# A change to a kernel

A Trainium2 kernel in Tile for eight cores. Each change is traced through the code before it is run; then its result is given, and at the end why.

## The inputs

From the reference program:

~~~python
D_MODEL = 2048
BATCH = 1
SEQ = 256
DEPTH = 1
BRANCH_W = D_MODEL // 2
N_BRANCHES = 3
CONV_A_WIDTH = 31
ATT_PATTERNS = ((128, 1), (512, 4), (2048, 16))
ATT_GROUPS = len(ATT_PATTERNS)
ATT_HEADS = 8
ATT_HEAD_DIM = BRANCH_W // ATT_HEADS
ATT_W = ATT_GROUPS * ATT_HEADS * ATT_HEAD_DIM
ATT_BLOCK = 128
CONV_C_WIDTH = 3
OFF_Q = 2 * BRANCH_W
OFF_K = OFF_Q + ATT_W
OFF_V = OFF_K + ATT_W
OFF_C = OFF_V + ATT_W
OFF_G = OFF_C + 3 * BRANCH_W
N_IN = OFF_G + N_BRANCHES * D_MODEL
MOE_EXPERTS = 64
MOE_TOPK = 8
MOE_GROUPS = 8
MOE_TOPK_GROUPS = 4
MOE_FFN = D_MODEL // 8
MOE_SHARED_FFN = MOE_FFN
MOE_ROUTED_SCALE = 2.5
MOE_BLOCK = 128
LN_EPS = 1e-5
NEG_INF = -1e30
kernel_name = "hybrid_gated_conformer_dilated_shortconv_moe"
_drawn_inputs = setup_float32
def setup_float32(seed: int = 0) -> dict:
    key = jax.random.key(0)
    ks = jax.random.split(key, 21)
    L, D, F = DEPTH, D_MODEL, MOE_FFN
    beta = (8.0 * DEPTH) ** -0.25
    def nrm(k, shape, scale):
        return jax.random.normal(k, shape, jnp.float32) * scale
    return {
        "x": nrm(ks[0], (BATCH, SEQ, D), 1.0),
        "w_in": nrm(ks[1], (L, D, N_IN), D ** -0.5),
        "conv_a_w": nrm(ks[2], (L, CONV_A_WIDTH, BRANCH_W), CONV_A_WIDTH ** -0.5),
        "conv_a_b": nrm(ks[3], (L, BRANCH_W), 0.01),
        "ln_a_g": 1.0 + nrm(ks[4], (L, BRANCH_W), 0.01),
        "ln_a_b": nrm(ks[5], (L, BRANCH_W), 0.01),
        "conv_c_w": nrm(ks[6], (L, CONV_C_WIDTH, BRANCH_W), CONV_C_WIDTH ** -0.5),
        "w_branch": nrm(ks[7], (L, N_BRANCHES, BRANCH_W, D), BRANCH_W ** -0.5),
        "w_out": nrm(ks[8], (L, D, D), D ** -0.5 * beta),
        "ln1_g": 1.0 + nrm(ks[9], (L, D), 0.01),
        "ln1_b": nrm(ks[10], (L, D), 0.01),
        "router_w": nrm(ks[11], (L, D, MOE_EXPERTS), D ** -0.5),
        "router_bias": nrm(ks[12], (L, MOE_EXPERTS), 0.01),
        "w_gate": nrm(ks[13], (L, MOE_EXPERTS, D, F), D ** -0.5),
        "w_up": nrm(ks[14], (L, MOE_EXPERTS, D, F), D ** -0.5),
        "w_down": nrm(ks[15], (L, MOE_EXPERTS, F, D), F ** -0.5 * beta),
        "ws_gate": nrm(ks[16], (L, D, MOE_SHARED_FFN), D ** -0.5),
        "ws_up": nrm(ks[17], (L, D, MOE_SHARED_FFN), D ** -0.5),
        "ws_down": nrm(ks[18], (L, MOE_SHARED_FFN, D), MOE_SHARED_FFN ** -0.5 * beta),
        "ln2_g": 1.0 + nrm(ks[19], (L, D), 0.01),
        "ln2_b": nrm(ks[20], (L, D), 0.01),
    }
def setup_float32(seed=0):
    import zlib
    import numpy as np
    out = dict(_drawn_inputs(seed))
    spreads = {}
    factors = {'conv_a_b': 3.419, 'ln_a_g': 4.488, 'ln_a_b': 10.77, 'ln2_g': 33.893, 'ln2_b': 33.377}
    for name, (base, spread) in spreads.items():
        noise = np.random.default_rng([zlib.crc32(name.encode()), seed]).standard_normal(out[name].shape)
        drawn = base * np.exp(spread * noise) if base else spread * noise
        out[name] = __import__('jax').numpy.asarray(drawn.astype(out[name].dtype))
    for name, factor in factors.items():
        out[name] = (out[name] * factor).astype(out[name].dtype)
    return out
def setup_inputs():
    return {k: jnp.asarray(v).astype(jnp.bfloat16) for k, v in setup_float32(0).items()}
~~~

## The kernel

This version passes the check below. Parts that the changes do not touch are left out, as marked.

~~~python
import math
import ml_dtypes
import numpy as np
import concourse.bass as bass
import concourse.tile as tile
from concourse import mybir
BF = mybir.dt.bfloat16
F32 = mybir.dt.float32
I32 = mybir.dt.int32
ACT = mybir.ActivationFunctionType
ALU = mybir.AluOpType
AX = mybir.AxisListType
SH = ("core_a", "core_b", "hbm")
ALPHA = 2.0 ** 0.25
EPS = 1e-5
OFF_G = 14336
DEPTH = 4
def input_shard_spec():
    return {
        "conv_a_w": (None, None, SH),
        "conv_a_b": (None, SH),
        "ln_a_g": (None, SH),
# ... lines 23 to 29 left out
    }
def _const_bf():
    c = np.zeros((128, 12, 128), np.float32)
    c[:, 0] = np.eye(128)
# ... lines 34 to 42 left out
    return c.reshape(128, 1536).astype(ml_dtypes.bfloat16)
def _const_f32():
    c = np.zeros((128, 4, 128), np.float32)
    c[:, 0] = np.eye(128)
    p = np.arange(128)
    c[:, 1] = (p[:, None] % 16 == p[None, :] % 16) / 2048.0
    c[:, 3, 0] = 512 + p
    c[:, 3, 1] = 640 + p
    c[:, 2] = 1.0
    return c.reshape(128, 512)
def _tab():
    e0 = [0, 1, 11, 12, 13, 2, 5, 18]
    e1 = [8, 3, 6, 9, 4, 7, 10, 19]
    t = np.zeros((8, 4), np.int32)
    t[:, 0] = e0
    t[:, 1] = e1
    t[7, 2] = 1
    return t
def kernel(tc, ins, outs):
# ... lines 62 to 65 left out
    cbf_d = nc.inline_tensor(_const_bf(), name="cbf")
# ... lines 67 to 69 left out
    with ExitStack() as es:
        pool = lambda name, bufs, **kw: es.enter_context(tc.tile_pool(name=name, bufs=bufs, **kw))
        cst = pool("cst", 1)
        ring = pool("ring", 20)
        wk = pool("wk", 1)
        psum = pool("ps", 4, space=bass.MemoryType.PSUM)
        def gu(shape, dt=F32):
            return psum.tile(shape, dt, name="gu", tag="gu", bufs=4)
        def keep_warm(n):
            p = psum.tile([128, 512], F32, name="ps", tag="ps")
            for _ in range(n):
                nc.tensor.matmul(p[:], ident, cbf[:, 8:12, :].rearrange("p a b -> p (a b)"), start=True, stop=True)
        def ps(shape, dt=F32, **kw):
            return psum.tile(shape, dt, name="ps", tag="ps", **kw)
        X0 = cst.tile([128, 8, 256], BF, name="X0")
        X1 = cst.tile([128, 8, 2, 256], BF, name="X1")
        G8 = cst.tile([128, 8, 4], F32, name="G8")
        AC = [cst.tile([128, 8, 256], BF, name=f"AC{n}") for n in range(3)]
        RS = cst.tile([128, 2, 8, 256], BF, name="RS")
        HF = cst.tile([128, 4096], BF, name="HF")
        HA = HF[:].rearrange("p (t m c) -> p m t c", m=8, t=2)
        W2 = cst.tile([128, 2, 8], F32, name="W2")
        Z = cst.tile([128, 16, 256], BF, name="Z")
        nc.gpsimd.memset(Z[:], 0.0)
        MX = Z[:].rearrange("p a b -> p (a b)")
        cbf = cst.tile([128, 12, 128], BF, name="cbf")
        cbf_v = cbf_d[:, :].rearrange("p (a b) -> p a b", a=12)
        nc.scalar.dma_start(out=cbf[:, 0:1, :], in_=cbf_v[:, 0:1, :])
        xn = wk.tile([128, 2, 2048], BF, name="xn", tag="xn")
# ... lines 99 to 103 left out
        cf = cst.tile([128, 4, 128], F32, name="cf")
        ident = cbf[:, 0, :]
# ... lines 106 to 110 left out
        SYNC = mybir.DependencyInfo(mybir.DependencyClass.Sync, mybir.DependencyReason.DATA)
        def wdma(dst, src):
            d = nc.sync.dma_start(out=dst, in_=src)
            if gate[0] is not None:
                tc.add_manual_dep(d.ins, gate[0].name, SYNC)
                gate[0] = None
            if len(wq) >= depth[0]:
                tc.add_manual_dep(d.ins, wq[-depth[0]].name, SYNC)
            wq.append(d.ins)
        def wload(src, shape):
            t = ring.tile([128, 2048], BF, name="w", tag="w")
            v = t[:]
            if len(shape) == 2:
                v = v.rearrange("p (a b) -> p a b", b=shape[1])
            h = shape[0] // 2
            for a in range(2):
                wdma(v[:, a * h:a * h + h], src[:, a * h:a * h + h])
            return v
        win_k = w_in.rearrange("(k p) c -> p k c", p=128)
        def win_piece(col):
            return [wload(win_k[:, 8 * h:8 * h + 8, bass.ds(col, 256)], (8, 256)) for h in range(2)]
        pieces = [win_piece(blk0 * 1024 + 256 * j) for j in range(4)]
# ... lines 133 to 138 left out
        kr = lambda nm, e: ins[nm][0, e].rearrange("(k p) f -> p k f", p=128)
        wg, wu, wd = [], [], []
        def load_gu(e):
            wg.append([wload(kr("w_gate", e)[:, 8 * h:8 * h + 8], (8, 256)) for h in range(2)])
            wu.append([wload(kr("w_up", e)[:, 8 * h:8 * h + 8], (8, 256)) for h in range(2)])
        def load_down(hh):
            wd.append([[wload(ins["w_down"][0, 4 * hh + 2 * g:4 * hh + 2 * g + 2, :, 512 * q:512 * q + 512].rearrange("e (f p) d -> p (e f) d", p=128), (4, 512))
                        for g in range(2)] for q in range(4)])
        wsg = [wload(ins["ws_gate"][0].rearrange("(k p) f -> p k f", p=128)[:, 8 * h:8 * h + 8], (8, 256)) for h in range(2)]
        wsu = [wload(ins["ws_up"][0].rearrange("(k p) f -> p k f", p=128)[:, 8 * h:8 * h + 8], (8, 256)) for h in range(2)]
        wsd = [wload(ins["ws_down"][0, 128 * j:128 * j + 128, :], (2048,)) for j in range(2)]
        ET = mybir.EngineType
        order = es.enter_context(tc.manual_schedule(engines={ET.PE, ET.Activation, ET.DVE, ET.Pool}))
        is7v = nc.vector.value_load(tab_d[bass.ds(pid, 1), 2:3], min_val=0, max_val=1)
        is7a = nc.scalar.value_load(tab_d[bass.ds(pid, 1), 2:3], min_val=0, max_val=1)
        warm = cst.tile([1, 2], F32, name="warm")
        nc.vector.memset(warm[:], 0.0)
        nc.scalar.activation(warm[:, 0:1], warm[:, 1:2], ACT.Tanh)
        xT = wk.tile([128, 16, 256], BF, name="xT", tag="xT")
# ... lines 158 to 164 left out
        rows = cst.tile([37, 128], BF, name="rows")
# ... lines 166 to 172 left out
        lnp = cst.tile([128, 4, 256], BF, name="lnp")
        for j, nm in enumerate(("ln1_g", "ln1_b", "ln2_g", "ln2_b")):
            nc.scalar.dma_start(out=lnp[:, j, :],
                                in_=ins[nm][0].rearrange("(q o c) -> q o c", q=8, o=1).broadcast_to([8, 16, 256]))
        xs = cst.tile([128, 2, 256], BF, name="xs")
        for t in range(2):
            nc.scalar.dma_start(out=xs[:, t, :], in_=x[bass.ds(pid * 32 + 16 * t, 16), :].rearrange("i (q c) -> q i c", q=8))
        rwb = cst.tile([128, 16, 64], BF, name="rwb")
        nc.scalar.dma_start(out=rwb[:], in_=ins["router_w"][0].rearrange("(k p) e -> p k e", p=128))
        rbias = cst.tile([32, 64], BF, name="rbias")
        nc.scalar.dma_start(out=rbias[:], in_=ins["router_bias"][:, :].broadcast_to([32, 64]))
        def proj_half(p, pc, t):
            for k in range(16):
                nc.tensor.matmul(p[:, t, :], pc[k // 8][:, k % 8, 128 * t:128 * t + 128], xT[:, k, :],
                                 start=(k == 0), stop=(k == 15))
        def proj_piece(pc):
            p = gu([128, 2, 256])
            for t in range(2):
                for k in range(16):
                    nc.tensor.matmul(p[:, t, :], pc[k // 8][:, k % 8, 128 * t:128 * t + 128], xT[:, k, :],
                                     start=(k == 0), stop=(k == 15))
            return p
        groups = [list(range(8))]
        shared = [X0, X1, G8, *AC, RS, HF, W2]
        with tc.collective(replica_groups=groups, shared_outs=[s[:] for s in shared], sems=30) as cc:
            sems = list(cc.sems)
            def bcast(dst, src, **kw):
                s = sems.pop()
                inc = cc.remote_dma_broadcast_einops(dst, src, remote_sem=s, **kw)
                cc.wait_inc(s, inc, acquire=[dst])
            def evac(j, p):
                for t in range(2):
                    T = 2 * j + t
                    d = (T % 2) * 8 + T // 2 - T
                    pos = T + (is7v if j < 4 else is7a) * d if d else T
                    (nc.vector.tensor_copy if j < 4 else nc.scalar.copy)(Z[:, bass.ds(pos, 1), :], p[:, t:t + 1, :])
            G = [wk.tile([128, 2, 256], F32, name=f"G{n}", tag="G", bufs=3) for n in range(3)]
            act = [wk.tile([128, 256], BF, name=f"act{n}") for n in range(3)]
            F = lambda shape, nm, **kw: wk.tile(shape, F32, name=nm, **kw)
            for j in range(4):
                evac(j, proj_piece(pieces[j]))
                if j == 0:
                    pp = ps([128, 64], BF)
                    nc.tensor.transpose(pp[:, 0:37], rows[:, :], ident[0:37, 0:37])
                    prm = cst.tile([128, 37], F32, name="prm")
# ... lines 218 to 221 left out
            for j in range(4, 8):
                evac(j, proj_piece(pieces[j]))
                if j == 4:
# ... lines 225 to 232 left out
                    NG = 5
# ... lines 234 to 266 left out
            Q = [X0[:, 5, :], X1[:, 1, 1, :], X1[:, 4, 1, :]]
            K = [X0[:, 6, :], X1[:, 2, 1, :], X1[:, 5, 1, :]]
            V = [X1[:, 0, 1, :], X1[:, 3, 1, :], X1[:, 6, 1, :]]
            scale = 128.0 ** -0.5
            S_ = [ps([128, 4, 128]), ps([128, 4, 128]), ps([128, 4, 128])]
# ... lines 272 to 278 left out
            vt = wk.tile([128, 3, 2, 128], BF, name="vt")
# ... lines 280 to 285 left out
            P = [wk.tile([128, 6, 128], BF, name=f"P{qt}", tag=f"P{qt}") for qt in range(2)]
            SV = [[(S_[0][:, 0:3, :], slice(0, 3))], [(S_[1][:], slice(0, 4)), (S_[2][:, 0:2, :], slice(4, 6))]]
# ... lines 288 to 325 left out
            bcast(AC[0][:], act[0][:], repeat="R p f -> S p R f")
            def branch(n):
                p = ps([128, 2, 256])
                for dtl in range(2):
                    for r in range(8):
                        nc.tensor.matmul(p[:, dtl, :], wb[n][:, r, 128 * dtl:128 * dtl + 128], AC[n][:, r, :], start=(r == 0), stop=(r == 7))
                return p
            mg = F([128, 2, 256], "mg", tag="mg")
            mt = F([128, 2, 256], "mt", tag="mt")
            PT = [wk.tile([128, 6, 128], BF, name=f"PT{qt}") for qt in range(2)]
# ... lines 336 to 357 left out
            mT = wk.tile([128, 2, 2, 128], BF, name="mT")
            for dtl in range(2):
                r_ = lambda a: a.rearrange("p (s t i) -> p t s i", t=2, i=16)
                nc.vector.tensor_tensor(mT[:, dtl].rearrange("p t (s i) -> p t s i", i=16), r_(mg[:, dtl]), r_(mt[:, dtl]), ALU.add)
            def rs_chunk(q, t):
                bcast(RS[32 * q:32 * q + 32, t], MX[:, 512 * (2 * q + t):512 * (2 * q + t + 1)], rearrange="R (S i) (m c) -> S (m i) R c", sizes=dict(i=16, c=256))
            for q in range(4):
# ... lines 365 to 385 left out
            def layer_norm(ts, base, base_scale, gi, outs_, warm=0):
                n = len(ts)
                pacc = ps([128, n, 256])
                for r in range(8):
                    nc.tensor.matmul(pacc[:], ident, RS[:, ts[0]:ts[0] + n, r, :], start=(r == 0), stop=(r == 7))
                if warm:
                    keep_warm(6)
                y = F([128, 2, 256], "y", tag="y")
                sq = F([128, 2, 256], "sq", tag="sq")
                s2 = F([128, 4], "s2", tag="s2")
                for t in range(n):
                    nc.vector.scalar_tensor_tensor(y[:, t], base[:, ts[t]], base_scale, pacc[:, t], ALU.mult, ALU.add, accum_out=s2[:, t:t + 1])
                    nc.scalar.activation(sq[:, t], y[:, t], ACT.Square, accum_out=s2[:, n + t:n + t + 1])
                pstat = ps([128, 4])
                nc.tensor.matmul(pstat[:, 0:2 * n], blkones, s2[:, 0:2 * n], start=True, stop=True)
                if warm:
                    keep_warm(8)
                m3 = F([128, 8], "m3", tag="m3")
                nc.vector.tensor_copy(m3[:, 0:2 * n], pstat[:, 0:2 * n])
                nc.vector.tensor_tensor(m3[:, 4:4 + n], m3[:, 0:n], m3[:, 0:n], ALU.mult)
                nc.vector.scalar_tensor_tensor(m3[:, 4:4 + n], m3[:, n:2 * n], EPS, m3[:, 4:4 + n], ALU.add, ALU.subtract)
                nc.gpsimd.tensor_tensor(m3[:, 6:6 + n], m3[:, 4:4 + n], nhalf[:, 0:n], ALU.pow)
                for t in range(n):
                    nc.vector.scalar_tensor_tensor(y[:, t], y[:, t], m3[:, t:t + 1], lnp[:, gi, :], ALU.subtract, ALU.mult)
                for o in outs_:
                    for t in range(n):
                        nc.vector.scalar_tensor_tensor(o[:, t], y[:, t], m3[:, 6 + t:7 + t], lnp[:, gi + 1, :], ALU.mult, ALU.add)
            hf = cst.tile([128, 2, 256], F32, name="hf")
            hb = cst.tile([128, 2, 256], BF, name="hb")
            layer_norm([0, 1], xs, ALPHA, 0, [hb, hf], warm=1)
            for t in range(2):
                bcast(HF[:, 2048 * t:2048 * t + 2048], hb[:, t, :], repeat="R (m i) c -> S (R i) (m c)", sizes=dict(i=16))
            apd = wk.tile([128, 2, 2, 240], BF, name="apd", tag="mt")
            nc.gpsimd.memset(apd[:], 0.0)
            hl = wk.tile([128, 2, 256], BF, name="hl")
            nc.vector.tensor_tensor(hl[:], hf[:], hb[:], ALU.subtract)
            hT2 = []
            for nm, src in (("h", hb), ("l", hl)):
                pht = ps([128, 4, 128], BF)
                for j in range(4):
                    nc.tensor.transpose(pht[:, j, :], src[:, j // 2, 128 * (j % 2):128 * (j % 2) + 128], ident)
                t_ = wk.tile([128, 2, 8, 2, 16], BF, name=f"hT{nm}")
# ... lines 428 to 434 left out
            R = lambda shape, nm: wk.tile(shape, F32, name=nm)
            SENT = -1e30
# ... lines 437 to 447 left out
            SENT = -1e30
# ... lines 449 to 466 left out
            sa = wk.tile([128, 2, 32], BF, name="sa")
# ... lines 468 to 481 left out
            nc.vector.reciprocal(ws[:], ws[:])
            gate[0] = nc.vector.tensor_scalar(wt[:], wt[:], ws[:, 0:1], 2.5, ALU.mult, ALU.mult).ins
            bcast(W2[:], wt[:], rearrange="R (t i) (S e) -> S (R i) t e", sizes=dict(t=2, e=8))
            load_gu(2)
            load_gu(3)
            load_down(0)
            for e in range(4, 8):
                load_gu(e)
            load_down(1)
            tri_ones = cbf[:, 8:10, :].rearrange("p a b -> p (a b)")
            zero_tri = cbf[:, 7:9, :].rearrange("p a b -> p (a b)")
            ones = cbf[:, 9, :]
            tri = cbf[:, 8, :]
            iota = cbf[:, 10:12, :].rearrange("p a b -> p (a b)")
            selb = wk.tile([128, 2, 8], BF, name="selb")
            nc.vector.tensor_scalar(selb[:], W2[:], 0.0, None, ALU.is_gt)
            ppos = ps([128, 3, 8])
            nc.tensor.matmul(ppos[:, 2, :], ones, selb[:, 0, :], start=True, stop=False)
            nc.tensor.matmul(ppos[:, 2, :], ones, selb[:, 1, :], start=False, stop=True)
            nc.tensor.matmul(ppos[:, 0, :], tri, selb[:, 0, :], start=True, stop=True)
            nc.tensor.matmul(ppos[:, 1, :], ones, selb[:, 0, :], start=True, stop=False)
            nc.tensor.matmul(ppos[:, 1, :], tri, selb[:, 1, :], start=False, stop=True)
            cnt = wk.tile([1, 8], I32, name="cnt")
            nc.vector.tensor_scalar(cnt[:], ppos[0:1, 2, :], 1.0, None, ALU.max)
            posm = wk.tile([128, 2, 8], F32, name="posm")
            nc.vector.tensor_scalar(posm[:], ppos[:, 0:2, :], -512.0, None, ALU.add)
            w2h = wk.tile([128, 2, 8], BF, name="w2h")
            w2l = wk.tile([128, 2, 8], BF, name="w2l")
            nc.vector.tensor_copy(w2h[:], W2[:])
            nc.vector.tensor_tensor(w2l[:], W2[:], w2h[:], ALU.subtract)
            engs = {"pe": nc.tensor, "act": nc.scalar, "dve": nc.vector}
            shp1, shp2 = {}, {}
            _, ns = nc.values_load_multi_w_load_instructions(
                cnt[0:1, 0:8], engines=[ET.PE, ET.Activation, ET.DVE], min_val=1, max_val=256,
                skip_runtime_bounds_check_because="a count of the 256 tokens, raised to at least 1")
            for nm, eng in engs.items():
                for e in range(8):
                    (shp1 if nm == "pe" else shp2)[nm, e] = eng.shape_register(e)
                for e in range(0, 8, 4):
                    if nm == "pe":
                        eng.move_shape([shp1[nm, e + i] for i in range(4)], [[(1, ns[e + i])] for i in range(4)])
                    else:
                        eng.move_shape([shp2[nm, e + i] for i in range(4)], [[(1, ns[e + i]), (256, 2)] for i in range(4)])
            AS = X1
            XT, SEL, SELT, AT = {}, {}, {}, {}
            def out_chunk(dst, p, i):
                (nc.vector.tensor_copy if i % 2 else nc.scalar.copy)(dst, p)
            shs = None
            WS, WSL, EG = {}, {}, {}
            def prep_sel(e):
                sel = SEL[e] = wk.tile([128, 2, 256], BF, name="sel", tag="sel", bufs=4)
                eng = nc.vector if e < 2 else nc.gpsimd
                for t in range(2):
                    eng.tensor_scalar(sel[:, t, :], iota, posm[:, t, e:e + 1], None, ALU.is_equal)
            def prep(e):
                sel = SEL[e]
                p = ps([128, 2, 256], BF)
                for sb in range(2):
                    for t in range(2):
                        nc.tensor.transpose(p[:, sb, 128 * t:128 * t + 128], sel[:, t, 128 * sb:128 * sb + 128], ident)
                st_ = SELT[e] = wk.tile([128, 2, 256], BF, name="selt", tag="selt", bufs=4)
                nc.scalar.copy(st_[:], p[:])
                pw = ps([128, 2])
                for sb in range(2):
                    for m, (t, w_) in enumerate(((0, w2h), (1, w2h), (0, w2l), (1, w2l))):
                        nc.tensor.matmul(pw[:, sb:sb + 1], sel[:, t, 128 * sb:128 * sb + 128], w_[:, t, e:e + 1], start=(m == 0), stop=(m == 3))
                wsl = WSL[e] = wk.tile([128, 2], F32, name="wsl", tag="wsl", bufs=4)
                nc.scalar.copy(wsl[:], pw[:])
            def stage_a(e):
                sel = SEL[e]
                xt = XT[e] = wk.tile([128, 16, 256], BF, name="xt", tag="xT" if e % 2 else "xn")
                sr = shp1["pe", e]
                for kk in range(8):
                    pg_ = ps([128, 2, 256])
                    for j in range(2):
                        k = 2 * kk + j
                        for t in range(2):
                            nc.tensor.matmul(pg_[:, j, :].shape_from_register(sr), HA[:, k // 2, t, 128 * (k % 2):128 * (k % 2) + 128],
                                             sel[:, t, :].shape_from_register(sr), start=(t == 0), stop=(t == 1))
                    if kk % 2:
                        q_ = shp2["dve", e]
                        nc.vector.tensor_copy(xt[:, 2 * kk:2 * kk + 2, :].shape_from_register(q_), pg_[:].shape_from_register(q_))
                    else:
                        q_ = shp2["act", e]
                        nc.scalar.activation(xt[:, 2 * kk:2 * kk + 2, :].shape_from_register(q_), pg_[:].shape_from_register(q_), ACT.Copy)
            def stage_b(e, o):
                g_ = gub[e % 2 + o]
                xt = XT[e]
                sr = shp1["pe", e]
                ww = wu[e] if o else wg[e]
                for ft in range(2):
                    for k in range(16):
                        nc.tensor.matmul(g_[:, ft, :].shape_from_register(sr), ww[k // 8][:, k % 8, 128 * ft:128 * ft + 128],
                                         xt[:, k, :].shape_from_register(sr), start=(k == 0), stop=(k == 15))
                if o == 0:
                    eg = EG[e] = wk.tile([128, 2, 256], F32, name="eg", tag="ca")
                    nc.scalar.activation(eg[:], g_[:], ACT.Tanh, scale=0.5)
                    nc.vector.scalar_tensor_tensor(eg[:], eg[:], 1.0, g_[:], ALU.add, ALU.mult)
                else:
                    ea = AT[e] = wk.tile([128, 2, 256], BF, name="ea", tag="ea", bufs=2)
                    nc.vector.scalar_tensor_tensor(ea[:], EG[e][:], 0.5, g_[:], ALU.mult, ALU.mult)
            def stage_c1(e):
                ea = AT[e]
                wsl = WSL[e]
                pt = ps([128, 2, 256], BF)
                for sb in range(2):
                    for f in range(2):
                        nc.tensor.transpose(pt[:, sb, 128 * f:128 * f + 128], ea[:, f, 128 * sb:128 * sb + 128], ident)
                asl = WS[e] = wk.tile([128, 2, 256], BF, name="asl", tag="asl", bufs=2)
                for sb in range(2):
                    nc.scalar.activation(asl[:, sb, :], pt[:, sb, :], ACT.Copy, scale=wsl[:, sb:sb + 1])
            def stage_c2(e):
                asl = WS[e]
                pas = ps([128, 2, 256])
                for f in range(2):
                    for sb in range(2):
                        nc.tensor.matmul(pas[:, f, :], asl[:, sb, 128 * f:128 * f + 128], SELT[e][:, sb, :], start=(sb == 0), stop=(sb == 1))
                nc.vector.tensor_copy(AS[:, e], pas[:])
            def shared_down():
                shp = ps([128, 2, 256])
                for t in range(2):
                    for q in range(8):
                        for f in range(2):
                            nc.tensor.matmul(shp[:, t, :], apd[:, f, t, 112 - 16 * q:240 - 16 * q], wsd[f][:, 256 * q:256 * q + 256],
                                             start=(q == 0 and f == 0), stop=(q == 7 and f == 1))
                nonlocal shs
                shs = wk.tile([128, 2, 256], F32, name="shs", tag="P0")
                nc.vector.scalar_tensor_tensor(shs[:], hf[:], ALPHA, shp[:], ALU.mult, ALU.add)
            def down_chunk(hh, q, t):
                p = ps([128, 512])
                for m in range(8):
                    nc.tensor.matmul(p[:], AS[:, 4 * hh + m // 2, m % 2, 128 * t:128 * t + 128], wd[hh][q][m // 4][:, m % 4, :], start=(m == 0), stop=(m == 7))
                d = MX[:, 512 * (2 * q + t):512 * (2 * q + t + 1)]
                if hh == 0:
                    out_chunk(d, p[:], t)
                else:
                    nc.vector.tensor_tensor(d, p[:], d, ALU.add)
                    bcast(RS[32 * q:32 * q + 32, t], d, rearrange="R (S i) (m c) -> S (m i) R c", sizes=dict(i=16, c=256))
            def finish(t):
                ob = wk.tile([128, 1, 256], BF, name="ob", tag="ob", bufs=2)
                layer_norm([t], shs, 1.0, 2, [ob])
                bcast(HF[:, 2048 * t:2048 * t + 2048], ob[:, 0, :], repeat="R (m i) c -> S (R i) (m c)", sizes=dict(i=16))
            for e in range(4):
                prep_sel(e)
            stage_a(0)
            prep(0)
            prep(1)
            for e in range(8):
                if e + 1 < 8 and e != 4:
                    stage_a(e + 1)
                stage_b(e, 0)
                if e >= 1 and e != 4:
                    stage_c1(e - 1)
                if e + 2 < 8:
                    prep(e + 2)
                stage_b(e, 2)
                if e >= 1 and e != 4:
                    stage_c2(e - 1)
                    if e + 3 < 8:
                        prep_sel(e + 3)
                if e == 4:
                    prep_sel(7)
                if e == 0:
                    shared_down()
                if e % 4 == 3:
                    stage_c1(e)
                    if e == 3:
                        stage_a(5)
                    stage_c2(e)
                    if e == 3:
                        for q in range(4):
                            for t in range(2):
                                down_chunk(0, q, t)
            for t in range(2):
                for q in range(4):
                    down_chunk(1, q, t)
                    if t == 1 and q == 2:
                        finish(0)
            keep_warm(12)
            finish(1)
        orow = out[0].rearrange("(r t i) d -> t r i d", t=2, i=16)
        for t in range(2):
            nc.sync.dma_start(out=orow[t], in_=HF[:, 2048 * t:2048 * t + 2048])
~~~

## The check

Each version is built for the chip and then run in the instruction-level simulator with its race detector on. The run must end, and the outputs must be finite and agree with the reference within bounds. A version can fail by a data race, a semaphore race, a deadlock, NaN or inf, wrong values, a read of memory that it has not written, or a refusal by the build. The simulator fills memory that was never written with NaN and refuses most reads of bytes that still belong to an earlier tile. Tile gives a tile its slot at its first write; tiles of one tag take their slots in the order in which the code first writes them, while other ready work may be reordered; a deadlock over slots is found when the kernel is built.

## Change 1, to the kernel above

~~~diff
--- before.py
+++ after.py
@@ -141,9 +141,11 @@
         def load_gu(e):
             wg.append([wload(kr("w_gate", e)[:, 8 * h:8 * h + 8], (8, 256)) for h in range(2)])
             wu.append([wload(kr("w_up", e)[:, 8 * h:8 * h + 8], (8, 256)) for h in range(2)])
-        def load_down(hh):
-            wd.append([[wload(ins["w_down"][0, 4 * hh + 2 * g:4 * hh + 2 * g + 2, :, 512 * q:512 * q + 512].rearrange("e (f p) d -> p (e f) d", p=128), (4, 512))
-                        for g in range(2)] for q in range(4)])
+        def load_down(q):
+            t = {}
+            for g in range(3, -1, -1):
+                t[g] = wload(ins["w_down"][0, 2 * g:2 * g + 2, :, 512 * q:512 * q + 512].rearrange("e (f p) d -> p (e f) d", p=128), (4, 512))
+            wd.append(t)
         wsg = [wload(ins["ws_gate"][0].rearrange("(k p) f -> p k f", p=128)[:, 8 * h:8 * h + 8], (8, 256)) for h in range(2)]
         wsu = [wload(ins["ws_up"][0].rearrange("(k p) f -> p k f", p=128)[:, 8 * h:8 * h + 8], (8, 256)) for h in range(2)]
         wsd = [wload(ins["ws_down"][0, 128 * j:128 * j + 128, :], (2048,)) for j in range(2)]
@@ -385,16 +387,18 @@
             nc.vector.memset(nhalf[:], -0.5)
             def layer_norm(ts, base, base_scale, gi, outs_, warm=0):
                 n = len(ts)
-                pacc = ps([128, n, 256])
-                for r in range(8):
-                    nc.tensor.matmul(pacc[:], ident, RS[:, ts[0]:ts[0] + n, r, :], start=(r == 0), stop=(r == 7))
+                pacc = []
+                for t in ts:
+                    pacc.append(ps([128, 256]))
+                    for r in range(8):
+                        nc.tensor.matmul(pacc[-1][:], ident, RS[:, t, r, :], start=(r == 0), stop=(r == 7))
                 if warm:
                     keep_warm(6)
                 y = F([128, 2, 256], "y", tag="y")
                 sq = F([128, 2, 256], "sq", tag="sq")
                 s2 = F([128, 4], "s2", tag="s2")
                 for t in range(n):
-                    nc.vector.scalar_tensor_tensor(y[:, t], base[:, ts[t]], base_scale, pacc[:, t], ALU.mult, ALU.add, accum_out=s2[:, t:t + 1])
+                    nc.vector.scalar_tensor_tensor(y[:, t], base[:, ts[t]], base_scale, pacc[t][:], ALU.mult, ALU.add, accum_out=s2[:, t:t + 1])
                     nc.scalar.activation(sq[:, t], y[:, t], ACT.Square, accum_out=s2[:, n + t:n + t + 1])
                 pstat = ps([128, 4])
                 nc.tensor.matmul(pstat[:, 0:2 * n], blkones, s2[:, 0:2 * n], start=True, stop=True)
@@ -417,6 +421,9 @@
                 bcast(HF[:, 2048 * t:2048 * t + 2048], hb[:, t, :], repeat="R (m i) c -> S (R i) (m c)", sizes=dict(i=16))
             apd = wk.tile([128, 2, 2, 240], BF, name="apd", tag="mt")
             nc.gpsimd.memset(apd[:], 0.0)
+            nc.gpsimd.memset(Z[:], 0.0)
+            SW = wk.tile([128, 2, 768], BF, name="SW")
+            nc.gpsimd.memset(SW[:], 0.0)
             hl = wk.tile([128, 2, 256], BF, name="hl")
             nc.vector.tensor_tensor(hl[:], hf[:], hb[:], ALU.subtract)
             hT2 = []
@@ -482,17 +489,19 @@
             nc.vector.reciprocal(ws[:], ws[:])
             gate[0] = nc.vector.tensor_scalar(wt[:], wt[:], ws[:, 0:1], 2.5, ALU.mult, ALU.mult).ins
             bcast(W2[:], wt[:], rearrange="R (t i) (S e) -> S (R i) t e", sizes=dict(t=2, e=8))
-            load_gu(2)
-            load_gu(3)
-            load_down(0)
-            for e in range(4, 8):
+            for e in range(2, 8):
                 load_gu(e)
-            load_down(1)
-            tri_ones = cbf[:, 8:10, :].rearrange("p a b -> p (a b)")
-            zero_tri = cbf[:, 7:9, :].rearrange("p a b -> p (a b)")
+            for q in range(4):
+                load_down(q)
             ones = cbf[:, 9, :]
             tri = cbf[:, 8, :]
             iota = cbf[:, 10:12, :].rearrange("p a b -> p (a b)")
+            shp = ps([128, 2, 256])
+            for t in range(2):
+                for q in range(8):
+                    for f in range(2):
+                        nc.tensor.matmul(shp[:, t, :], apd[:, f, t, 112 - 16 * q:240 - 16 * q], wsd[f][:, 256 * q:256 * q + 256],
+                                         start=(q == 0 and f == 0), stop=(q == 7 and f == 1))
             selb = wk.tile([128, 2, 8], BF, name="selb")
             nc.vector.tensor_scalar(selb[:], W2[:], 0.0, None, ALU.is_gt)
             ppos = ps([128, 3, 8])
@@ -501,56 +510,63 @@
             nc.tensor.matmul(ppos[:, 0, :], tri, selb[:, 0, :], start=True, stop=True)
             nc.tensor.matmul(ppos[:, 1, :], ones, selb[:, 0, :], start=True, stop=False)
             nc.tensor.matmul(ppos[:, 1, :], tri, selb[:, 1, :], start=False, stop=True)
+            cntf = wk.tile([128, 8], F32, name="cntf")
             cnt = wk.tile([1, 8], I32, name="cnt")
             nc.vector.tensor_scalar(cnt[:], ppos[0:1, 2, :], 1.0, None, ALU.max)
             posm = wk.tile([128, 2, 8], F32, name="posm")
             nc.vector.tensor_scalar(posm[:], ppos[:, 0:2, :], -512.0, None, ALU.add)
-            w2h = wk.tile([128, 2, 8], BF, name="w2h")
-            w2l = wk.tile([128, 2, 8], BF, name="w2l")
-            nc.vector.tensor_copy(w2h[:], W2[:])
-            nc.vector.tensor_tensor(w2l[:], W2[:], w2h[:], ALU.subtract)
-            engs = {"pe": nc.tensor, "act": nc.scalar, "dve": nc.vector}
-            shp1, shp2 = {}, {}
-            _, ns = nc.values_load_multi_w_load_instructions(
-                cnt[0:1, 0:8], engines=[ET.PE, ET.Activation, ET.DVE], min_val=1, max_val=256,
-                skip_runtime_bounds_check_because="a count of the 256 tokens, raised to at least 1")
-            for nm, eng in engs.items():
-                for e in range(8):
-                    (shp1 if nm == "pe" else shp2)[nm, e] = eng.shape_register(e)
-                for e in range(0, 8, 4):
-                    if nm == "pe":
-                        eng.move_shape([shp1[nm, e + i] for i in range(4)], [[(1, ns[e + i])] for i in range(4)])
-                    else:
-                        eng.move_shape([shp2[nm, e + i] for i in range(4)], [[(1, ns[e + i]), (256, 2)] for i in range(4)])
-            AS = X1
-            XT, SEL, SELT, AT = {}, {}, {}, {}
-            def out_chunk(dst, p, i):
-                (nc.vector.tensor_copy if i % 2 else nc.scalar.copy)(dst, p)
-            shs = None
-            WS, WSL, EG = {}, {}, {}
+            nc.vector.tensor_scalar(cntf[:], ppos[:, 2, :], 1.0, None, ALU.max)
+            SEL = {}
             def prep_sel(e):
                 sel = SEL[e] = wk.tile([128, 2, 256], BF, name="sel", tag="sel", bufs=4)
                 eng = nc.vector if e < 2 else nc.gpsimd
                 for t in range(2):
                     eng.tensor_scalar(sel[:, t, :], iota, posm[:, t, e:e + 1], None, ALU.is_equal)
-            def prep(e):
-                sel = SEL[e]
-                p = ps([128, 2, 256], BF)
-                for sb in range(2):
-                    for t in range(2):
-                        nc.tensor.transpose(p[:, sb, 128 * t:128 * t + 128], sel[:, t, 128 * sb:128 * sb + 128], ident)
-                st_ = SELT[e] = wk.tile([128, 2, 256], BF, name="selt", tag="selt", bufs=4)
-                nc.scalar.copy(st_[:], p[:])
-                pw = ps([128, 2])
-                for sb in range(2):
-                    for m, (t, w_) in enumerate(((0, w2h), (1, w2h), (0, w2l), (1, w2l))):
-                        nc.tensor.matmul(pw[:, sb:sb + 1], sel[:, t, 128 * sb:128 * sb + 128], w_[:, t, e:e + 1], start=(m == 0), stop=(m == 3))
-                wsl = WSL[e] = wk.tile([128, 2], F32, name="wsl", tag="wsl", bufs=4)
-                nc.scalar.copy(wsl[:], pw[:])
+            for e in range(4):
+                prep_sel(e)
+            CAP = 512.0
+            offf = wk.tile([128, 9], F32, name="offf")
+            nc.vector.tensor_reduce(offf[:, 1:2], cntf[:], AX.X, ALU.max)
+            gp = nc.gpsimd
+            gp.memset(offf[:, 0:1], 0.0)
+            for e in range(1, 8):
+                gp.tensor_tensor(offf[:, e + 1:e + 2], offf[:, e:e + 1], cntf[:, e:e + 1], ALU.add)
+            nvf = wk.tile([128, 12], F32, name="nvf")
+            tot = offf[:, 8:9]
+            fits = wk.tile([128, 1], F32, name="fits")
+            gp.tensor_scalar(fits[:], tot, CAP, None, ALU.is_le)
+            gp.tensor_scalar(nvf[:, 0:8], offf[:, 0:8], fits[:, 0:1], None, ALU.mult)
+            gp.tensor_scalar(nvf[:, 8:9], tot, CAP, None, ALU.min)
+            for i, b in ((9, 256.0), (10, 384.0)):
+                gp.tensor_scalar(nvf[:, i:i + 1], tot, b, 511.0, ALU.is_gt, ALU.mult)
+            gp.tensor_scalar(nvf[:, 9:11], nvf[:, 9:11], 1.0, None, ALU.add)
+            gp.tensor_scalar(nvf[:, 11:12], tot, CAP, None, ALU.is_gt)
+            nvi = wk.tile([1, 12], I32, name="nvi")
+            gp.tensor_copy(nvi[:], nvf[0:1, :])
+            wfit = wk.tile([128, 2, 8], F32, name="wfit")
+            gp.tensor_scalar(wfit[:], W2[:], fits[:, 0:1], None, ALU.mult)
+            why = "a count of the 256 tokens, raised to at least 1"
+            load = lambda a, engines, lo, hi, w: nc.values_load_multi_w_load_instructions(
+                a, engines=engines, min_val=lo, max_val=hi, skip_runtime_bounds_check_because=w)[1]
+            ns = load(cnt[0:1, 0:8], [ET.PE, ET.Activation, ET.DVE], 1, 256, why)
+            pe_n = [nc.tensor.shape_register(e) for e in range(8)]
+            shp2 = {"act": [nc.scalar.shape_register(e) for e in range(8)], "dve": [nc.vector.shape_register(e) for e in range(8)]}
+            for e in range(0, 8, 4):
+                nc.tensor.move_shape(pe_n[e:e + 4], [[(1, ns[e + i])] for i in range(4)])
+                nc.scalar.move_shape(shp2["act"][e:e + 4], [[(1, ns[e + i]), (256, 2)] for i in range(4)])
+                nc.vector.move_shape(shp2["dve"][e:e + 4], [[(1, ns[e + i]), (256, 2)] for i in range(4)])
+            shs = wk.tile([128, 2, 256], F32, name="shs", tag="P0")
+            nc.vector.scalar_tensor_tensor(shs[:], hf[:], ALPHA, shp[:], ALU.mult, ALU.add)
+            EA = X1
+            XT, EG = {}, {}
+            offp = load(nvi[0:1, 0:8], [ET.Pool], 0, 512, "an offset, zero unless all slots fit in 512")
+            def pack_sel(e):
+                for t in range(2):
+                    gp.tensor_scalar(SW[:, t, bass.ds(offp[e], 256)], iota, posm[:, t, e:e + 1], wfit[:, t, e:e + 1], ALU.is_equal, ALU.mult)
             def stage_a(e):
                 sel = SEL[e]
                 xt = XT[e] = wk.tile([128, 16, 256], BF, name="xt", tag="xT" if e % 2 else "xn")
-                sr = shp1["pe", e]
+                sr = pe_n[e]
                 for kk in range(8):
                     pg_ = ps([128, 2, 256])
                     for j in range(2):
@@ -559,15 +575,15 @@
                             nc.tensor.matmul(pg_[:, j, :].shape_from_register(sr), HA[:, k // 2, t, 128 * (k % 2):128 * (k % 2) + 128],
                                              sel[:, t, :].shape_from_register(sr), start=(t == 0), stop=(t == 1))
                     if kk % 2:
-                        q_ = shp2["dve", e]
+                        q_ = shp2["dve"][e]
                         nc.vector.tensor_copy(xt[:, 2 * kk:2 * kk + 2, :].shape_from_register(q_), pg_[:].shape_from_register(q_))
                     else:
-                        q_ = shp2["act", e]
+                        q_ = shp2["act"][e]
                         nc.scalar.activation(xt[:, 2 * kk:2 * kk + 2, :].shape_from_register(q_), pg_[:].shape_from_register(q_), ACT.Copy)
             def stage_b(e, o):
                 g_ = gub[e % 2 + o]
                 xt = XT[e]
-                sr = shp1["pe", e]
+                sr = pe_n[e]
                 ww = wu[e] if o else wg[e]
                 for ft in range(2):
                     for k in range(16):
@@ -578,87 +594,122 @@
                     nc.scalar.activation(eg[:], g_[:], ACT.Tanh, scale=0.5)
                     nc.vector.scalar_tensor_tensor(eg[:], eg[:], 1.0, g_[:], ALU.add, ALU.mult)
                 else:
-                    ea = AT[e] = wk.tile([128, 2, 256], BF, name="ea", tag="ea", bufs=2)
-                    nc.vector.scalar_tensor_tensor(ea[:], EG[e][:], 0.5, g_[:], ALU.mult, ALU.mult)
-            def stage_c1(e):
-                ea = AT[e]
-                wsl = WSL[e]
-                pt = ps([128, 2, 256], BF)
-                for sb in range(2):
-                    for f in range(2):
-                        nc.tensor.transpose(pt[:, sb, 128 * f:128 * f + 128], ea[:, f, 128 * sb:128 * sb + 128], ident)
-                asl = WS[e] = wk.tile([128, 2, 256], BF, name="asl", tag="asl", bufs=2)
-                for sb in range(2):
-                    nc.scalar.activation(asl[:, sb, :], pt[:, sb, :], ACT.Copy, scale=wsl[:, sb:sb + 1])
-            def stage_c2(e):
-                asl = WS[e]
-                pas = ps([128, 2, 256])
-                for f in range(2):
-                    for sb in range(2):
-                        nc.tensor.matmul(pas[:, f, :], asl[:, sb, 128 * f:128 * f + 128], SELT[e][:, sb, :], start=(sb == 0), stop=(sb == 1))
-                nc.vector.tensor_copy(AS[:, e], pas[:])
-            def shared_down():
-                shp = ps([128, 2, 256])
-                for t in range(2):
-                    for q in range(8):
-                        for f in range(2):
-                            nc.tensor.matmul(shp[:, t, :], apd[:, f, t, 112 - 16 * q:240 - 16 * q], wsd[f][:, 256 * q:256 * q + 256],
-                                             start=(q == 0 and f == 0), stop=(q == 7 and f == 1))
-                nonlocal shs
-                shs = wk.tile([128, 2, 256], F32, name="shs", tag="P0")
-                nc.vector.scalar_tensor_tensor(shs[:], hf[:], ALPHA, shp[:], ALU.mult, ALU.add)
-            def down_chunk(hh, q, t):
-                p = ps([128, 512])
-                for m in range(8):
-                    nc.tensor.matmul(p[:], AS[:, 4 * hh + m // 2, m % 2, 128 * t:128 * t + 128], wd[hh][q][m // 4][:, m % 4, :], start=(m == 0), stop=(m == 7))
-                d = MX[:, 512 * (2 * q + t):512 * (2 * q + t + 1)]
-                if hh == 0:
-                    out_chunk(d, p[:], t)
-                else:
-                    nc.vector.tensor_tensor(d, p[:], d, ALU.add)
-                    bcast(RS[32 * q:32 * q + 32, t], d, rearrange="R (S i) (m c) -> S (m i) R c", sizes=dict(i=16, c=256))
-            def finish(t):
-                ob = wk.tile([128, 1, 256], BF, name="ob", tag="ob", bufs=2)
-                layer_norm([t], shs, 1.0, 2, [ob])
-                bcast(HF[:, 2048 * t:2048 * t + 2048], ob[:, 0, :], repeat="R (m i) c -> S (R i) (m c)", sizes=dict(i=16))
-            for e in range(4):
-                prep_sel(e)
+                    nc.vector.scalar_tensor_tensor(EA[:, e], EG[e][:], 0.5, g_[:], ALU.mult, ALU.mult)
             stage_a(0)
-            prep(0)
-            prep(1)
             for e in range(8):
-                if e + 1 < 8 and e != 4:
+                if e + 1 < 8:
                     stage_a(e + 1)
                 stage_b(e, 0)
-                if e >= 1 and e != 4:
-                    stage_c1(e - 1)
-                if e + 2 < 8:
-                    prep(e + 2)
                 stage_b(e, 2)
-                if e >= 1 and e != 4:
-                    stage_c2(e - 1)
-                    if e + 3 < 8:
-                        prep_sel(e + 3)
+                if e < 4:
+                    prep_sel(e + 4)
+                    pack_sel(2 * e)
+                    pack_sel(2 * e + 1)
                 if e == 4:
-                    prep_sel(7)
-                if e == 0:
-                    shared_down()
-                if e % 4 == 3:
-                    stage_c1(e)
-                    if e == 3:
-                        stage_a(5)
-                    stage_c2(e)
-                    if e == 3:
-                        for q in range(4):
+                    why2 = "an offset, size or flag clamped where it was computed"
+                    offs = load(nvi[0:1, 0:8], [ET.PE], 0, 512, why2)
+                    cap_ = load(nvi[0:1, 8:11], [ET.PE, ET.Activation, ET.DVE], 1, 512, why2)
+                    ovf = load(nvi[0:1, 11:12], [ET.PE, ET.DVE], 0, 1, why2)[0]
+                    pe_o = [None] + [nc.tensor.shape_register(8 + i) for i in range(7)]
+                    pe_i = [None] + [nc.tensor.shape_register(15 + i) for i in range(7)]
+                    for a in (1, 5):
+                        b = min(a + 4, 8)
+                        nc.tensor.move_shape(pe_o[a:b], [[(1, ns[i]), (offs[i], 2)] for i in range(a, b)])
+                        nc.tensor.move_shape(pe_i[a:b], [[(1, ns[i]), (0, 2)] for i in range(a, b)])
+                    blk = {}
+                    for nm, eng, base in (("pe", nc.tensor, 22), ("act", nc.scalar, 8), ("dve", nc.vector, 8)):
+                        blk[nm] = [eng.shape_register(base + i) for i in range(3)]
+                        eng.move_shape(blk[nm], [[(1, cap_[i])] for i in range(3)])
+            pw = ps([128, 4, 256], BF)
+            for b in range(4):
+                for t in range(2):
+                    nc.tensor.transpose(pw[:, b, 128 * t:128 * t + 128], SW[:, t, 128 * b:128 * b + 128], ident)
+            SWT = wk.tile([128, 4, 256], BF, name="SWT")
+            nc.scalar.copy(SWT[:], pw[:])
+            for arm in tc.Switch({ET.PE: ovf, ET.DVE: ovf}, 2):
+                if arm == 1:
+                    AS = wk.tile([128, 8, 2, 256], BF, name="AS", tag="xn")
+                    for e in range(8):
+                        so = wk.tile([128, 2, 256], BF, name="so", tag="sel", bufs=4)
+                        for t in range(2):
+                            nc.vector.tensor_scalar(so[:, t, :], iota, posm[:, t, e:e + 1], W2[:, t, e:e + 1], ALU.is_equal, ALU.mult)
+                        p = ps([128, 2, 2, 256], BF)
+                        for sb in range(2):
                             for t in range(2):
-                                down_chunk(0, q, t)
+                                nc.tensor.transpose(p[:, 0, sb, 128 * t:128 * t + 128], so[:, t, 128 * sb:128 * sb + 128], ident)
+                            for f in range(2):
+                                nc.tensor.transpose(p[:, 1, sb, 128 * f:128 * f + 128], EA[:, e, f, 128 * sb:128 * sb + 128], ident)
+                        tr = wk.tile([128, 2, 2, 256], BF, name="tr", tag="ca")
+                        nc.vector.tensor_copy(tr[:], p[:])
+                        pa = ps([128, 2, 256])
+                        for f in range(2):
+                            for sb in range(2):
+                                nc.tensor.matmul(pa[:, f, :], tr[:, 1, sb, 128 * f:128 * f + 128], tr[:, 0, sb, :], start=(sb == 0), stop=(sb == 1))
+                        nc.vector.tensor_copy(AS[:, e], pa[:])
+                    for q in range(4):
+                        for t in range(2):
+                            p = ps([128, 512])
+                            for m in range(16):
+                                nc.tensor.matmul(p[:], AS[:, m // 2, m % 2, 128 * t:128 * t + 128], wd[q][m // 4][:, m % 4, :], start=(m == 0), stop=(m == 15))
+                            nc.vector.tensor_copy(MX[:, 512 * (2 * q + t):512 * (2 * q + t + 1)], p[:])
+            YT, PY = {}, {}
+            def down_y(q):
+                PY[q] = [gu([128, 512]) for _ in range(4)]
+                for e in range(7, -1, -1):
+                    for j in range(4):
+                        for f in range(2):
+                            w_ = wd[q][e // 2][:, (e % 2) * 2 + f, 128 * j:128 * j + 128]
+                            p = PY[q][j]
+                            if e:
+                                nc.tensor.matmul(p[:].shape_from_register(pe_o[e]), w_,
+                                                 EA[:, e, f, :].unsqueeze(1).broadcast_to([128, 2, 256]).shape_from_register(pe_i[e]), start=(f == 0), stop=(f == 1))
+                            else:
+                                nc.tensor.matmul(p[:, 0:256].shape_from_register(pe_n[0]), w_, EA[:, e, f, :].shape_from_register(pe_n[0]), start=(f == 0), stop=(f == 1))
+                yt = YT[q] = wk.tile([128, 8, 512], BF, name="yt", tag="xT" if q % 2 else "xn")
+                for j in range(4):
+                    if j % 2:
+                        nc.vector.tensor_copy(yt[:, j, :].shape_from_register(blk["dve"][0]), PY[q][j][:].shape_from_register(blk["dve"][0]))
+                    else:
+                        nc.scalar.activation(yt[:, j, :].shape_from_register(blk["act"][0]), PY[q][j][:].shape_from_register(blk["act"][0]), ACT.Copy)
+            def down_t(q):
+                yt = YT[q]
+                for h in range(2):
+                    p = ps([128, 2, 512], BF)
+                    for j in range(4):
+                        for b in range(2):
+                            nc.tensor.transpose(p[:, b, 128 * j:128 * j + 128], yt[:, j, 128 * (2 * h + b):128 * (2 * h + b) + 128], ident)
+                    if h == 0:
+                        nc.scalar.copy(yt[:, 4:6, :], p[:])
+                    else:
+                        for b in range(2):
+                            r_ = blk["dve"][1 + b]
+                            nc.vector.tensor_copy(yt[:, 6 + b, :].shape_from_register(r_), p[:, b, :].shape_from_register(r_))
+            def down_s(q):
+                yt = YT[q]
+                for t in range(2):
+                    p = ps([128, 512])
+                    for b in (0, 2, 3, 1):
+                        l_ = SWT[:, b, 128 * t:128 * t + 128]
+                        if b < 2:
+                            nc.tensor.matmul(p[:], l_, yt[:, 4 + b, :], start=(b == 0), stop=(b == 1))
+                        else:
+                            r_ = blk["pe"][b - 1]
+                            nc.tensor.matmul(p[:].shape_from_register(r_), l_, yt[:, 4 + b, :].shape_from_register(r_), start=False, stop=False)
+                    d = MX[:, 512 * (2 * q + t):512 * (2 * q + t + 1)]
+                    nc.vector.tensor_tensor(d, p[:], d, ALU.add)
+                    rs_chunk(q, t)
+            for q in range(4):
+                down_y(q)
+                if q >= 1:
+                    down_s(q - 1)
+                down_t(q)
+            keep_warm(3)
+            down_s(3)
+            keep_warm(12)
+            ob = wk.tile([128, 2, 256], BF, name="ob")
+            layer_norm([0, 1], shs, 1.0, 2, [ob])
             for t in range(2):
-                for q in range(4):
-                    down_chunk(1, q, t)
-                    if t == 1 and q == 2:
-                        finish(0)
-            keep_warm(12)
-            finish(1)
+                bcast(HF[:, 2048 * t:2048 * t + 2048], ob[:, t, :], repeat="R (m i) c -> S (R i) (m c)", sizes=dict(i=16))
         orow = out[0].rearrange("(r t i) d -> t r i d", t=2, i=16)
         for t in range(2):
             nc.sync.dma_start(out=orow[t], in_=HF[:, 2048 * t:2048 * t + 2048])
~~~

### Trace

1. The hunks in order.
 - `load_down(q)`: four `w` ring tiles per q, loaded g = 3 to 0.
 - `layer_norm`: one `ps` bank per t.
 - New memset of `Z`; new `SW` [128,2,768].
 - Load order: 24 gate/up tiles, then 16 down tiles; shared down product moved earlier.
 - `cntf`, `offf`, `nvf`, `nvi`, `wfit`, shape registers, `pack_sel`.
 - Stage b writes `EA` = X1; the prep, c1 and c2 stages go.
 - `SWT`; a two-way Switch with `AS` (tag xn), `so` (sel), `tr` (ca).
 - `down_y`, `down_t`, `down_s` with `yt` (tags xn/xT), four `gu` banks, `ps` banks.
 - One final `layer_norm([0, 1], ...)`.

2. Does the ring deadlock? Tag `w` has 20 slots. The loop reads gate/up for e = 2 to 7 in load order. The arm reads all 16 down tiles before `down_y(0)`; 16 fit in 20. `down_y` runs e = 7 to 0 and `wd[q][e // 2]` runs 3 to 0, the load order. No cycle.

3. `layer_norm`: both calls have ts = [0, 1], so `pacc[t]` has indices 0 and 1. Two accumulators, the first warm tile and `pstat` make four `ps` banks; the second warm tile reuses a freed one. `m3` reaches column 8 with n = 2. Legal.

4. `nc.gpsimd.memset(Z[:], 0.0)`: does it overtake the earlier sends from `MX`? Those sends are accesses of the same tile, so Tile orders the memset after them. Later `d` is added onto zero, or onto the arm's result. `apd` is filled in omitted lines, and these must precede the W2 broadcast since no printed later line writes it. The moved `shp` product therefore has its operands.

5. Offsets. `offf[:, 0]` = 0, and `offf[:, 1]` is the maximum count M rather than the count of expert 0. Then off[e+1] = off[e] + cnt[e]. Is M a mistake? `pe_o[e]` is [(1, n), (off, 2)], so each expert e ≥ 1 writes columns 0..n-1 as well as off..off+n-1. The first copy stays below M = off[1], so it damages no other expert, and e = 0 comes last to place its own columns. Columns n0..M-1 hold some other expert's numbers, which are finite and carry zero weight. So M is needed.

6. Is every PSUM column below tot written? The expert with count M covers 0..M-1, and the others abut up to tot = off[8]. With example counts of 40 for expert 0, M = 50 and the rest filling, off[1] = 50 and coverage runs to tot without a gap. In each bank the order is f = 0 with start, then f = 1 at once. A start clears bits in the bank, not data (the Trainium skill's PSUM page), so earlier experts' columns survive.

7. `SW`: the largest offset is 512, and 512 + 256 = 768, the width. `pack_sel` runs 0..7 on Pool in order. Each window's tail past its count is zero because no posm equals iota there, and the next window starts no later than where that tail ends. The memset initialises the rest. The `SWT` transpose reads columns 0..511, all written. Two fp32 pointer scalars share a dtype.

8. `sel` slots: four. `prep_sel(e+4)` in trip e follows `stage_a(e)` in the previous trip. Trip 0 writes sel 4 after `stage_a(0)`; trip 3 writes sel 7, and `stage_a(7)` is in trip 6. `xt` of e+1 waits for `stage_b(e-1)`. `gu` slots pass from `gub` to PY after expert 7's last reads. No cycle. Space shrinks: `selt`, `asl` and `ea` (8 KiB) go, while `SW` and `SWT` (5 KiB) come.

9. PSUM sizes: `pw` 4·256·2 = 2048 bytes, arm `p` 2048, `down_t` `p` 2·512·2 = 2048. One bank each. The Switch arm uses only PE and DVE, the engines keyed. Shape register indices reach 24 on PE; the Trainium skill does not state a limit.

10. Collective order: each core sends RS chunks after its `stage_a` reads of HA, and the last HF broadcast follows receipt of all chunks. The broadcast count is unchanged (8 + 2), so the semaphore supply holds.

11. `yt`: who writes the bytes `down_t` reads? `yt` is a fresh [128,8,512] tile in slot xn or xT. `down_y` writes `yt[:, j, :].shape_from_register(blk["act"][0])`, and the DVE likewise, with size `cap_[0]` = min(tot, 512). For tot = 300, columns 0..299 of each j < 4 are written. `down_t` then does `nc.tensor.transpose(..., yt[:, j, 128 * (2 * h + b):128 * (2 * h + b) + 128], ident)` with no register, for h, b in 0..1: it reads columns 0..511. Columns 300..511 of j = 0..3 have no writer in this tile.

12. Does another line write them first? The only other `yt` writes are planes 4:6 and 6+b, after the transposes and on other planes. No memset of `yt` exists. The slot previously held expert 6's `xt` (tag xn) or expert 7's (tag xT), or `AS` if the overflow arm ran. Those bytes still belong to an earlier tile; for q = 2 and 3 they may be from the previous `yt`, also an earlier tile.

13. Do later registers save it? `blk["dve"][1 + b]` restricts the copy out of PSUM to 1 or 512 columns, and zero rows of `SWT` cancel stale finite rows arithmetically. Both act after the transpose has read its operand. The value would come out right; the read itself remains. For tot at most 384, block 3 is read wholly unwritten.

14. Could tot be 512 exactly or above? Over 512, `cap_[0]` is 512 but all offsets are zero, so PSUM columns past M are unwritten in PY and the copy reads those. Only tot = 512 exactly on every core avoids it, an unlikely count. By contrast `stage_b` reads `xt` only through `shape_from_register(sr)`, matching the write.

15. `down_s`: blocks 2 and 3 read 1 or 512 columns, matching the DVE's writes; b = 0 starts across the full bank and b = 1 ends it. Sound.

16. Ranking: the ring, slots, offsets and collectives hold. The static transposes over register-sized `yt` rows are met on every schedule at `down_t(0)`. The forecast is a refused read of bytes belonging to the earlier tile in tag xn. The residual doubt is whether the simulator follows ownership at byte level under register-shaped writes.

Verdict before the run: it reads memory that it has not written, or goes out of bounds (chance of passing: 27 in 100).

### Result

The version passed the check.

## Why change 1 passed

A near version produced NaN or inf:

~~~text
concourse.bass_interp.WorkerFailure: Worker process crashed during simulation: 2 (exit code 1), 4 (exit code 1), 5 (exit code 1), 6 (exit code 1), 7 (exit code 1), 8 (exit code 1)
Worker 2 raised bass_rust.NonfiniteError: ps_2548 has 27648 nan elements, 21.09375%
(The other workers' errors are in this exception's `raised`, and on stderr.)
~~~

From that version to this one:

~~~diff
--- before.py
+++ after.py
@@ -423,4 +423,6 @@
             nc.gpsimd.memset(apd[:], 0.0)
             nc.gpsimd.memset(Z[:], 0.0)
+            SW = wk.tile([128, 2, 768], BF, name="SW")
+            nc.gpsimd.memset(SW[:], 0.0)
             hl = wk.tile([128, 2, 256], BF, name="hl")
             nc.vector.tensor_tensor(hl[:], hf[:], hb[:], ALU.subtract)
@@ -558,5 +560,4 @@
             EA = X1
             XT, EG = {}, {}
-            SW = wk.tile([128, 2, 768], BF, name="SW")
             offp = load(nvi[0:1, 0:8], [ET.Pool], 0, 512, "an offset, zero unless all slots fit in 512")
             def pack_sel(e):
~~~

`SW` is the place a line has to save. Each `pack_sel(e)` writes 256 columns from `offp[e]`, so together the windows reach `offp[7]` + 256. The transposes into `pw` then read columns 0 to 511 with static slices. `nc.gpsimd.memset(SW[:], 0.0)` fills whatever the windows leave.

The near version created `SW` without that memset. Its message fits `pw`: [128, 4, 256] has 131072 elements, and 27648 are 21.09375% of them. One `SW` column becomes 256 elements of `pw`, so 108 columns were never written. On worker 2 that likely puts the last window's end at 404 and `offp[7]` at 148.

`yt` also has columns that its register-shaped copies skip, yet the static transposes passed. Likely the slots of tags `xn` and `xT` already held written, finite data. Stale rows of planes 4 to 7 meet zero rows of `SWT` in `down_s`. In planes 6 and 7 the 1-or-512 registers also limit both the copy and the matmul.

The deciding rule is the stated check: never-written memory is NaN, and most reads of bytes that still belong to an earlier tile are refused, though these transposes' reads were not.

On a chip. No chip run of this version is shown, and a pass in the simulator leaves that open.

The trace in hindsight. Step 12 left the stale bytes with an earlier tile, step 13 kept the read as a fault on that ground, and step 16 ranked on it; the check refuses most such reads, but it did not refuse this transpose's. Step 11 is right: the transposes of `yt[:, j, 128 * (2 * h + b):...]` do read columns that this tile never wrote. The trace then assumed, unchecked, that the check refuses a transpose's read of bytes that stay with `xt` until `yt` writes them. The stated rule gives a tile its slot at its first write, and the earlier tenant is finished by then. Old finite bytes are not NaN, so the transposes carried no NaN into PSUM. Step 13 had already shown that the values cancel, which left only the guess that the check refuses the transpose's read.

Step 14's remark on the overflow case is separate: stale PSUM columns there are read by the copies out of `PY`, before they meet a `SWT` that `wfit` makes zero. The printed lines do not show that case to have been run.

Step 7 did reach the real hazard and closed it with the right line, the `SW` memset, though it gave it no weight at the end. The ring, window and bank counts hold.

To carry over. When a write whose shape or offset comes from a register is followed by a full-size `nc.tensor.transpose`, separate never-written bytes (`SW` without its memset) from stale finite bytes of an earlier tile in the slot; most reads of such stale bytes are refused, though these transposes' reads were not. Then check that zero weights or matching registers remove the stale rows.
